# A change to a kernel

A Trainium2 kernel in raw Bass. Each change is traced through the code before it is run; then its result is given, and at the end why.

## The inputs

From the reference program:

~~~python
D_MODEL = 1024
BATCH = 1
SEQ = 512
DEPTH = 2
N_EVEN = (DEPTH + 1) // 2
N_ODD = DEPTH // 2
D_FF = 2816
MIX_WIDTH = D_MODEL
HALF = MIX_WIDTH // 2
CONV_WIDTH = 4
RG_WIDTH = HALF
RG_BLOCKS = 8
RG_BLK = RG_WIDTH // RG_BLOCKS
RG_C = 8.0
ML_HEADS = 4
ML_DH = HALF // ML_HEADS
ML_CHUNK = 64
ML_NORM_EPS = 1e-6
RK_WIDTH = HALF
RK_HEADS = 8
RK_DH = RK_WIDTH // RK_HEADS
RK_DECAY_LORA = 32
RK_A_LORA = 32
RK_G_LORA = 64
RK_NORM_EPS = 64e-5
GLA_HEADS = 4
GLA_DK = 64
GLA_DV = HALF // GLA_HEADS
GLA_GATE_LORA = 16
GLA_TAU = 16.0
GLA_CHUNK = 64
GLA_NORM_EPS = 1e-5
DEEPNORM_ALPHA = (2.0 * DEPTH) ** 0.25
DEEPNORM_BETA = (8.0 * DEPTH) ** -0.25
LN_EPS = 1e-5
EVEN_SIZES = (RG_WIDTH, RG_WIDTH, 2 * HALF, HALF, HALF, 2 * ML_HEADS)
EVEN_IN = sum(EVEN_SIZES)
RK_SIZES = (RK_WIDTH, RK_WIDTH, RK_WIDTH, RK_DECAY_LORA, RK_A_LORA, RK_G_LORA)
RK_IN = sum(RK_SIZES)
GLA_SIZES = (GLA_HEADS * GLA_DK, GLA_HEADS * GLA_DK, HALF, GLA_GATE_LORA, HALF)
GRID_W = 64
NA_KH = 8
def setup_inputs(seed=0):
    out = dict(first_inputs(seed))
    for name, value in second_inputs(seed + 1).items():
        if name != "x":
            out[name + "_2"] = value
    return out
def setup_inputs(seed=0):
    import zlib
    import numpy as np
    out = dict(_drawn_inputs(seed))
    spreads = {}
    factors = {'mem_norm_g_2': 2.716}
    for name, (base, spread) in spreads.items():
        noise = np.random.default_rng([zlib.crc32(name.encode()), seed]).standard_normal(out[name].shape)
        drawn = base * np.exp(spread * noise) if base else spread * noise
        out[name] = __import__('jax').numpy.asarray(drawn.astype(out[name].dtype))
    for name, factor in factors.items():
        out[name] = (out[name] * factor).astype(out[name].dtype)
    return out
~~~

## The kernel

This version passes the check below. Parts that the changes do not touch are left out, as marked.

~~~python
from contextlib import ExitStack, nullcontext
import numpy as np
import concourse.bass as bass
from concourse import mybir
from dataclasses import dataclass
F32 = mybir.dt.float32
F32R = mybir.dt.float32r
ALU = mybir.AluOpType
ACT = mybir.ActivationFunctionType
AX_X = mybir.AxisListType.X
P = 128
S = 512
# ... lines 13 to 35 left out
    def __init__(self, sem, base=PRIME):
        self.sem, self.base = sem, base
    def at(self, n):
        return self.base + n
# ... lines 40 to 62 left out
    at = 0
# ... lines 64 to 119 left out
    at, out = 0, {}
# ... lines 121 to 129 left out
        at = start[name]
# ... lines 131 to 170 left out
    def wait(self, n=None):
# ... lines 172 to 192 left out
def program(nc, t):
# ... lines 194 to 197 left out
    with ctx:
# ... lines 199 to 218 left out
        bank = [two_banks[:, 0:S], two_banks[:, S:]]
# ... lines 220 to 229 left out
        hi_ready, lo_ready, chunk_used = signal("hi_ready"), signal("lo_ready"), signal("chunk_used")
# ... lines 231 to 242 left out
        bank_free = [signal("bank_free0"), signal("bank_free1")]
        dve_chain, act_chain = signal("dve_chain"), signal("act_chain")
# ... lines 245 to 250 left out
        attended, h_ready, y_ready, pair_ready = (signal(n) for n in ("attended", "h_ready", "y_ready", "pair_ready"))
# ... lines 252 to 311 left out
        def linear(pe, out, s, at, kts, hi, lo, first=True, last=True, group=True):
# ... lines 313 to 329 left out
        def stage_block(joined=False):
            if not joined:
                blocks.close()
                open_block[0] = blocks.enter_context(nc.Block())
            return nullcontext(open_block[0])
        def quarter(w, q):
            return w.rearrange("p (v c) -> p v c", v=2)[:, :, 256 * q:256 * q + 256]
        with stage_block() as block:
# ... lines 338 to 511 left out
        def centre_vector(dve, n, scale, b, before=BEFORE, shift=SHIFT):
# ... lines 513 to 623 left out
        def swiglu(l, which):
# ... lines 625 to 628 left out
            with scope:
# ... lines 630 to 641 left out
                with stage_block(True) as block:
# ... lines 643 to 789 left out
        def mixer_out(l, begun, rest, ready):
# ... lines 791 to 794 left out
            with scope:
# ... lines 796 to 806 left out
                with stage_block(True) as block:
# ... lines 808 to 893 left out
                def at(kb, *shape, rows=P):
                    n = int(np.prod(shape))
                    ap = arena[0:rows, kb * 256:kb * 256 + n]
                    return ap.rearrange("p (a b) -> p a b", b=shape[-1])
# ... lines 898 to 905 left out
        def even_project(n0, at, U, QK, O, VT, fr, rate, ucol):
# ... lines 907 to 915 left out
            with stage_block(True) as block:
# ... lines 917 to 922 left out
                def _(pe):
                    def chunk(i, u):
                        s = (n0 + u) % 2
                        pe.wait_ge(lo_ready.sem, i * 2 + (PRIME + n0 + u + 1))
                        pe.wait_ge(bank_free[u].sem, bank_free[u].at(0) + i)
# ... lines 928 to 936 left out
                    def turn_v():
                        pe.wait_ge(bank_free[0].sem, bank_free[0].at(4))
# ... lines 939 to 960 left out
                def _(act):
                    ch = Chain(act, act_chain)
                    split = ahead(split_hi, act, n0, n, 1)
                    def leave(j, out, k, f):
# ... lines 965 to 967 left out
                        ins.then_inc(bank_free[j % 2].sem, 1)
# ... lines 969 to 977 left out
                    for j in range(n):
# ... lines 979 to 987 left out
                        elif j == GATES:
# ... lines 989 to 991 left out
                            ins.then_inc(bank_free[j % 2].sem, 1)
                            act.wait_ge(bank_free[j % 2].sem, bank_free[j % 2].at(j // 2 + 1))
# ... lines 994 to 1035 left out
                        elif j >= OO:
                            if j == OO:
                                silu(6)
                                silu(7)
                                act.wait_ge(y_ready.sem, y_ready.at(4))
                            leave(j, O, 2 * (j - OO), ACT.Sigmoid)
                @block.vector
                def _(dve):
                    ch = Chain(dve, dve_chain)
                    split = ahead(split_lo, dve, n0, n, 1)
                    def causal_conv(j, out, k, name, tiles, done):
# ... lines 1047 to 1056 left out
                                ins = dve.scalar_tensor_tensor(out=o, in0=b(v)[:, 0:S - d], scalar=w(v, i), in1=o,
                                                               op0=ALU.mult, op1=ALU.add)
                                ch.add(ins)
                        ch.wait()
                        dve.sem_inc(done.sem, 2)
                        dve.sem_inc(bank_free[j % 2].sem, 1)
                    def rg_scan(k):
                        dve.wait_ge(gates_ready.sem, gates_ready.at(12 + k + 1))
                        ch.add(dve.tensor_scalar(E[:, k, :], E[:, k, :], -1.0, 1.0, ALU.mult, ALU.add))
                        ch.add(dve.tensor_tensor(I[:, k, :], I[:, k, :], R[:, k, :], ALU.mult))
                        ch.wait()
                        ch.add(dve.tensor_tensor_scan(U[:, k, :], E[:, k, :], I[:, k, :], 0.0, ALU.mult, ALU.add))
                        dve.wait_ge(bank_free[0].sem, bank_free[0].at(3))
                        ch.wait()
                        dve.tensor_tensor(U[:, k, :], U[:, k, :], RG[:, k, :], ALU.mult).then_inc(y_ready.sem, 1)
                    lead_vector(dve, n0)
                    for j in range(n):
                        if j > 1:
                            split(j // 2, j % 2)
                        if j < GATES:
                            causal_conv(j, U, 2 * j, "rg_conv", 4, u_ready)
                        if j == 1:
                            lam = cols[:, col_at["rg_lambda"]:col_at["rg_lambda"] + 4]
                            ch.add(dve.tensor_scalar(rate[:, 4:8], lam, -1.0, 0.0, ALU.mult, ALU.max))
                            dve.wait_ge(decay_ready.sem, decay_ready.at(1))
                            ch.wait()
                            ch.add(dve.tensor_tensor(rate[:, 0:4], rate[:, 0:4], rate[:, 4:8], ALU.add))
                            ch.wait()
                            ch.add(dve.tensor_scalar(rate[:, 4:8], rate[:, 0:4], -8.0, None, ALU.mult))
                            ch.wait()
                            dve.tensor_scalar(rate[:, 0:4], rate[:, 0:4], 4.0, None, ALU.mult).then_inc(inflow_ready.sem, 1)
                        elif j == RGG:
                            ch.add(dve.memset(fr[:, 5, :], 1.0))
                            dve.wait_ge(rows_ready.sem, rows_ready.at(1))
                            ch.add(dve.tensor_scalar(rows[:, 1, :], rows[:, 1, :], 0.0, None, ALU.min))
                            ch.wait()
                            ch.add(dve.tensor_tensor(fr[:, 0, :], rows[:, 1, :], fr[:, 0, :], ALU.subtract))
                            ch.wait()
                            ch.add(dve.tensor_tensor_scan(fr[:, 1, :], fr[:, 5, :], fr[:, 0, :], 0.0, ALU.mult, ALU.add))
                            ch.wait()
                            dve.tensor_tensor(fr[:, 2, :], rows[:, 0, :], fr[:, 1, :], ALU.subtract).then_inc(frame_ready.sem, 1)
                            dve.wait_ge(frame_ready.sem, frame_ready.at(1))
                            ch.add(dve.tensor_tensor_scan(fr[:, 3, :], fr[:, 2, :], fr[:, 2, :], 0.0, ALU.max, ALU.max))
                            ch.wait()
                            ch.add(dve.tensor_tensor(fr[:, 4, :], fr[:, 1, :], fr[:, 3, :], ALU.add))
                        elif j == VV:
                            dve.wait_ge(gates_ready.sem, gates_ready.at(4))
                            for k in range(4):
                                ch.add(dve.tensor_tensor(I[:, k, :], I[:, k, :], U[:, k, :], ALU.mult))
                        elif j == VV + 1:
                            dve.wait_ge(gates_ready.sem, gates_ready.at(12))
                            for k in range(4):
                                ch.add(dve.tensor_scalar(E[:, k, :], E[:, k, :], 1.0, None, ALU.add))
                            ch.wait()
                            for k in range(4):
                                ch.add(dve.tensor_tensor(I[:, k, :], I[:, k, :], E[:, k, :], ALU.mult))
                            for k in range(4):
                                ins = dve.tensor_tensor(E[:, k, :], TH[:, k, :], E[:, k, :], ALU.mult)
                            ins.then_inc(centred.sem, 1)
                            dve.wait_ge(centred.sem, centred.at(1))
                        if QKK <= j < OO:
                            causal_conv(j, QK, 2 * (j - QKK), "ml_conv", 8, qk_ready)
                            if j < QKK + 2:
                                rg_scan(2 * (j - QKK))
                                rg_scan(2 * (j - QKK) + 1)
                @block.gpsimd
                def _(pool):
                    lead_pool(pool)
            loads.advance(16)
            end_stage(bank_free0=7, bank_free1=6, psum_ready=4, act_chain=4, decay_ready=1, gates_ready=16, inflow_ready=1,
                      y_ready=4, u_ready=4, qk_ready=8, rows_ready=1, frame_ready=1, centred=1, vt_psum=NS + 1, vt_ready=NS,
                      dve_chain=6 * 8 + 3 + 6 + 4 + 8 + 4 * 3, **lead_counts())
        def mlstm(at, U, QK, O, VT, fr, ucol):
            H4, ST = 4, S // P
            scale = float(P) ** -0.5
            W = [at(56 + 8 * m, ST, S) for m in range(2)]
            EM = at(88, 2, S)
            H = at(8, 2, S)
            sq, rs = at(32, 2, S), at(36, 2, S)
            def span(st):
# ... lines 1137 to 1143 stand in the diff
                        pe.wait_ge(weight_arg.sem, weight_arg.at(h))
                        pe.wait_ge(floor_ready.sem, floor_ready.at(h))
                        pe.matmul(bank[6][:, :], const[f"pick{h}"][0:4], fr[:, 3, :], start=True, stop=True)
                        pe.matmul(bank[7][:, :], const[f"pick{h}"][0:4], fr[:, 4, :], start=True, stop=True)\
                            .then_inc(psum_ready.sem, 1)
                    def scores(h):
                        pe.wait_ge(inflow_ready.sem, inflow_ready.at(ST * h))
                        for st in range(ST):
                            mm = pe.matmul(score_at(st), QK[:, 4 + h, st * P:(st + 1) * P], QK[:, h, span(st)],
                                           start=True, stop=True)
                        mm.then_inc(score_ready.sem, 1)
                    def sums(h):
                        pe.wait_ge(h_ready.sem, h_ready.at(h))
                        for st in range(ST):
                            pe.wait_ge(masked.sem, masked.at(ST * h + st + 1))
                            pe.matmul(bank[4][:, span(st)], VT[:, st, h * P:(h + 1) * P], W[h % 2][:, st, span(st)],
                                      start=st == 0, stop=st == ST - 1)
                            mm = pe.matmul(bank[5][:, span(st)], const["ones"], W[h % 2][:, st, span(st)],
                                           start=st == 0, stop=st == ST - 1)
                        mm.then_inc(attended.sem, 1)
                    def mean(h):
                        pe.wait_ge(h_ready.sem, h_ready.at(h + 1))
                        pe.wait_ge(scale_ready.sem, scale_ready.at(2 * h - 1))
                        pe.matmul(bank[3][:, :], const["mean_p"], H[:, h % 2, :], start=True, stop=True).then_inc(mean_ready.sem, 1)
# ... lines 1168 to 1174 stand in the diff
                            mean(h - 1)
                        if h + 1 < H4:
                            frame(h + 1)
                        if h == H4:
                            pe.wait_ge(split_ready.sem, split_ready.at(4))
                            part_of_output(pe, c_next[0], 1, range(0, 4), True)
                        if h < H4:
                            sums(h)
                        if h:
                            variance(h - 1)
                        if h + 1 < H4:
                            scores(h + 1)
                        if h == H4 - 1:
                            pe.wait_ge(lo_ready.sem, PRIME + c_next[0] + 1)
                            pe.wait_ge(split_ready.sem, split_ready.at(4))
                            part_of_output(pe, c_next[0], 0, range(0, 4), True)
                @block.scalar
                def _(act):
                    def weights(h):
                        act.wait_ge(psum_ready.sem, psum_ready.at(h + 1))
                        act.wait_ge(h_ready.sem, h_ready.at(h - 1))
                        act.activation(EM[:, h % 2, :], bank[7][:, :], ACT.Exp, scale=-1.0).then_inc(floor_ready.sem, 1)
                        act.wait_ge(weight_arg.sem, weight_arg.at(h + 1))
                        for st in range(ST):
                            w = W[h % 2][:, st, span(st)]
                            ins = act.activation(w, w, ACT.Exp, scale=-1.0)
                        ins.then_inc(weight_ready.sem, 1)
                    def over_den(h):
                        e = EM[:, h % 2, :]
                        act.wait_ge(gates_ready.sem, gates_ready.at(h + 1))
                        act.activation(e, e, ACT.Ln).then_inc(decay_ready.sem, 1)
                        act.wait_ge(decay_ready.sem, decay_ready.at(2 * h + 1))
                        act.activation(e, e, ACT.Exp, scale=-1.0).then_inc(decay_ready.sem, 1)
                    def square(h):
                        act.wait_ge(centred.sem, centred.at(h + 1))
                        act.wait_ge(square_used.sem, square_used.at(h - 1))
                        act.activation(sq[:, h % 2, :], H[:, h % 2, :], ACT.Square).then_inc(square_ready.sem, 1)
                    def factor(h):
                        r = rs[:, h % 2, :]
                        act.wait_ge(square_used.sem, square_used.at(h + 1))
                        act.wait_ge(y_ready.sem, y_ready.at(h - 1))
                        act.activation(r, bank[3][:, :], ACT.Ln, bias=col("eps_ml")).then_inc(scale_ready.sem, 1)
                        act.wait_ge(scale_ready.sem, scale_ready.at(2 * h + 1))
                        act.activation(r, r, ACT.Exp, scale=-0.5).then_inc(scale_ready.sem, 1)
                    def round_y(h):
# ... lines 1220 to 1225 stand in the diff
                    for h in range(H4 + 1):
                        if h:
                            square(h - 1)
                        if h + 1 < H4:
                            weights(h + 1)
                        if h < H4:
                            over_den(h)
                        if h:
                            factor(h - 1)
                            round_y(h - 1)
                @block.vector
                def _(dve):
                    ch = Chain(dve, dve_chain)
                    def weight_args(h):
                        dve.wait_ge(psum_ready.sem, psum_ready.at(h + 1))
                        dve.wait_ge(attended.sem, attended.at(h - 1))
                        for st in range(ST):
                            ins = dve.tensor_scalar(W[h % 2][:, st, span(st)], bank[6][:, span(st)],
                                                    ucol[:, st * 4 + h:st * 4 + h + 1], 0.0, ALU.subtract, ALU.max)
                        ins.then_inc(weight_arg.sem, 1)
                    def weigh(h):
                        dve.wait_ge(score_ready.sem, score_ready.at(h + 1))
                        dve.wait_ge(weight_ready.sem, weight_ready.at(h + 1))
                        for st in range(ST):
                            w = W[h % 2][:, st, span(st)]
                            dve.scalar_tensor_tensor(out=w, in0=score_at(st), scalar=scale, in1=w, op0=ALU.mult, op1=ALU.mult)\
                                .then_inc(inflow_ready.sem, 1)
                    def denominator(h):
                        e = EM[:, h % 2, :]
                        dve.wait_ge(attended.sem, attended.at(h + 1))
                        dve.wait_ge(floor_ready.sem, floor_ready.at(h + 1))
                        ch.add(dve.tensor_tensor(e, bank[5][:, :], e, ALU.max))
                        ch.wait()
                        dve.scalar_tensor_tensor(out=e, in0=bank[5][:, :], scalar=-1.0, in1=e, op0=ALU.mult,
                                                 op1=ALU.max).then_inc(gates_ready.sem, 1)
                    def divide(h):
                        dve.wait_ge(decay_ready.sem, decay_ready.at(2 * h + 2))
                        dve.wait_ge(rest_ready.sem, rest_ready.at(h - 1))
                        dve.tensor_tensor(H[:, h % 2, :], bank[4][:, :], EM[:, h % 2, :], ALU.mult).then_inc(h_ready.sem, 1)
                    def centre(h):
                        hb = H[:, h % 2, :]
                        dve.wait_ge(mean_ready.sem, mean_ready.at(h + 1))
                        dve.tensor_tensor(hb, hb, bank[3][:, :], ALU.subtract).then_inc(centred.sem, 1)
                    def gate(h):
                        hb = H[:, h % 2, :]
                        dve.wait_ge(scale_ready.sem, scale_ready.at(2 * h + 2))
                        ch.add(dve.scalar_tensor_tensor(out=hb, in0=hb, scalar=col("ml_norm_g", h), in1=rs[:, h % 2, :],
                                                        op0=ALU.mult, op1=ALU.mult))
                        ch.wait()
                        dve.tensor_tensor(hb, hb, O[:, h, :], ALU.mult).then_inc(y_ready.sem, 1)
                    weight_args(0)
                    for h in range(H4 + 1):
                        if h < H4:
                            weigh(h)
                        if h:
                            centre(h - 1)
                        if h + 1 < H4:
                            weight_args(h + 1)
                        if h < H4:
                            denominator(h)
                            divide(h)
                        if h:
                            gate(h - 1)
                @block.gpsimd
                def _(pool):
                    for h in range(H4 + 1):
                        if h < H4:
                            for st in range(ST):
                                pool.wait_ge(inflow_ready.sem, inflow_ready.at(ST * h + st + 1))
                                d = W[h % 2][:, st, st * P:(st + 1) * P]
                                pool.affine_select(out=d, in_=d, pattern=[[1, P]], compare_op=ALU.is_ge, fill=0.0,
                                                   base=0, channel_multiplier=-1).then_inc(masked.sem, 1)
                            pool.wait_ge(x_ready.sem, x_ready.at(h + 1))
                            pool.tensor_tensor(x_lo[:, h, :], U[:, h, :], x_hi[:, h, :].bitcast(F32), ALU.subtract)\
                                .then_inc(split_ready.sem, 1)
                        if h:
                            pool.wait_ge(rounded.sem, rounded.at(h))
                            pool.tensor_tensor(x_lo[:, 3 + h, :], H[:, (h - 1) % 2, :], x_hi[:, 3 + h, :].bitcast(F32),
                                               ALU.subtract).then_inc(rest_ready.sem, 1)
            end_stage(psum_ready=H4, score_ready=H4, weight_arg=H4, weight_ready=H4, inflow_ready=ST * H4, floor_ready=H4,
                      masked=ST * H4, attended=H4, gates_ready=H4, decay_ready=2 * H4, h_ready=H4, mean_ready=H4, centred=H4,
                      square_ready=H4, square_used=H4, scale_ready=2 * H4, y_ready=H4, rounded=H4, x_ready=4, rest_ready=H4,
                      split_ready=4, dve_chain=2 * H4)
# ... lines 1309 to 1313 left out
                def at(kb, *shape, rows=P):
                    n = int(np.prod(shape))
                    ap = arena[0:rows, int(kb * 256):int(kb * 256) + n]
                    return ap if len(shape) == 1 else ap.rearrange("p (a b) -> p a b", b=shape[1])
# ... lines 1318 to 1325 left out
        def gla(n0, at, RK, one_less, OG, lora, scan_reset):
# ... lines 1327 to 1345 left out
            with stage_block(True) as block:
# ... lines 1347 to 1357 left out
                def _(pe):
                    def first_tile(j):
                        i, u, s = j // 2, j % 2, (n0 + j) % 2
                        pe.wait_ge(lo_ready.sem, PRIME + n0 + j + 1)
                        pe.wait_ge(bank_free[u].sem, bank_free[u].at(i))
# ... lines 1363 to 1368 left out
                    def gates():
                        pe.wait_ge(loads_done, loads.at(48))
                        pe.wait_ge(bank_free[0].sem, bank_free[0].at(1))
# ... lines 1372 to 1374 left out
                    def turn_v(b):
                        if b >= 2:
                            pe.wait_ge(gates_ready.sem, gates_ready.at(1))
                        pe.wait_ge(bank_free[0].sem, bank_free[0].at(2))
                        pe.wait_ge(bank_free[1].sem, bank_free[1].at(2))
# ... lines 1380 to 1451 left out
                def _(act):
                    ch = Chain(act, act_chain)
                    split = ahead(split_hi, act, n0, n, 1)
                    def leave(j):
# ... lines 1456 to 1463 left out
                        ins.then_inc(bank_free[j % 2].sem, 1)
# ... lines 1465 to 1509 left out
                def _(dve):
                    ch = Chain(dve, dve_chain)
# ... lines 1512 to 1518 left out
                    def shift(j):
# ... lines 1520 to 1530 left out
                        last.then_inc((bank_free[j % 2] if j else product_ready).sem, 1)
# ... lines 1532 to 1551 left out
                    for j in range(n):
# ... lines 1553 to 1571 left out
                        elif j == 4:
# ... lines 1573 to 1580 left out
                            dve.wait_ge(bank_free[0].sem, bank_free[0].at(3))
# ... lines 1582 to 1596 left out
            end_stage(bank_free0=6, bank_free1=5, product_ready=1, psum_ready=1, vt_psum=NB + 2, decay_ready=3,
                      vt_ready=NB + 2, score_ready=2, qk_ready=2, masked=2, state_ready=2 * NC, attended=H4, act_chain=2,
                      gates_ready=5, frame_ready=2, dve_chain=2 + 13 + 3, **lead_counts())
# ... lines 1600 to 1639 left out
        def rwkv_features(n0, at, RK, one_less, KD, BI, BV, GO, last, masks, kappa, lora, reset):
# ... lines 1641 to 1650 left out
            with stage_block() as block:
# ... lines 1652 to 1759 left out
                def _(dve):
                    ch = Chain(dve, dve_chain)
# ... lines 1762 to 1808 left out
            end_stage(rows_ready=4, gates_ready=4, psum_ready=4, square_ready=4, square_used=4, product_ready=4,
                      attended=4, h_ready=4, scale_ready=8, scaled=4, frame_ready=4, decay_ready=4, r_scaled=4, rest_ready=4, gate_psum=2, mem_scaled=KT, kv_used=MEMORY_AHEAD, dve_chain=4 * 3, act_chain=4 * 2)
        def rwkv_solve(at, KD, BI, BD, low, OG, GO):
# ... lines 1812 to 1830 left out
            with stage_block() as block:
                @block.sync
                def _(sp):
                    for ks, out in squares:
                        sp.dma_start(out, t["mem"][:, ks, :].rearrange("p k m -> p (k m)")).then_inc(mem_loaded, 16)
                    sp.wait_ge(dve_chain.sem, dve_chain.at(1))
# ... lines 1837 to 1918 left out
                def _(act):
# ... lines 1920 to 1924 left out
                    def factor(h):
                        r = rs[:, h % 2, :]
                        act.wait_ge(square_used.sem, square_used.at(h + 1))
                        act.wait_ge(y_ready.sem, y_ready.at(h - 1))
# ... lines 1929 to 1931 left out
                    def gain(h):
                        act.wait_ge(y_ready.sem, y_ready.at(h + 1))
# ... lines 1934 to 1948 left out
                    def memory_factor():
                        act.wait_ge(mean_ready.sem, mean_ready.at(H4 + 1))
                        act.wait_ge(y_ready.sem, y_ready.at(H4 - 1))
# ... lines 1952 to 1997 left out
                def _(pool):
                    for h in range(H4 + 1):
                        if h < H4:
# ... lines 2001 to 2003 left out
                            pool.tensor_tensor(OG[:, h, :], OG[:, h, :], GO[:, h, :], ALU.mult).then_inc(y_ready.sem, 1)
# ... lines 2005 to 2007 left out
                    pool.wait_ge(y_ready.sem, y_ready.at(H4))
                    pool.memset(BD[:, :, 0:C], 0.0).then_inc(pool_zero.sem, 1)
                @block.vector
                def _(dve):
                    ch = Chain(dve, dve_chain)
# ... lines 2013 to 2048 left out
            end_stage(mem_squared=3, z_ready=1, kv_used=KV - MEMORY_AHEAD, kv_values=DEPTH, kv_keys=DEPTH, pool_zero=1, inverse_ready=2, corner_ready=NB, corner_psum=4, corner_copied=2, masked=2 * NB, score_ready=2 * NB, columns_zero=1, dve_chain=2 + 2 * (C - 1), mean_ready=H4 + 2, centred=H4,
                      square_ready=H4, square_used=H4, scale_ready=2 * H4 + 2, y_ready=H4, h_ready=H4, rounded=H4, rest_ready=H4)
        def rwkv_chunks(at, RK, KD, BI, BV, BD, last, strict, incl, half_centre, lora):
# ... lines 2052 to 2074 left out
            with stage_block() as block:
                @block.tensor
                def _(pe):
# ... lines 2078 to 2118 left out
                    def front(b):
                        turn(b, 3)
                        pe.wait_ge(y_ready.sem, y_ready.at(b))
# ... lines 2122 to 2209 left out
                def _(act):
# ... lines 2211 to 2214 left out
                    def leave(b):
# ... lines 2216 to 2219 left out
                        ins.then_inc(y_ready.sem, 1)
                    def square(b):
                        act.wait_ge(y_ready.sem, y_ready.at(b + 1))
# ... lines 2223 to 2299 left out
                def _(dve):
                    ch = Chain(dve, dve_chain)
# ... lines 2302 to 2353 left out
            end_stage(y_ready=NB, score_ready=3 * NB, vt_psum=4 * NB, decay_ready=2 * NB, vt_ready=4 * NB,
# ... lines 2355 to 2357 left out
                      split_ready=NB, dve_chain=8 * NB)
# ... lines 2359 to 2365 left out
        def next_vector(dve, work, gain, l, acc, n0):
# ... lines 2367 to 2375 left out
            def gained(t, k):
                z = work[:, k, halves[t]]
                dve.scalar_tensor_tensor(out=z, in0=z, scalar=of_next(nb.gain, nb.layer, k), in1=FACTOR[:, halves[t]],
                                         op0=ALU.mult, op1=ALU.mult).then_inc(y_ready.sem, 1)
            def residual(t, k):
                x = X[:, k, halves[t]]
                dve.wait_ge(y_ready.sem, y_ready.at(t * KT + k + 1))
# ... lines 2383 to 2511 left out
        def next_counts(more=True):
# ... lines 2513 to 2518 left out
            else:
                counts["y_ready"] = n
# ... lines 2521 to 2610 left out
        def project_qkv(l, n0, n, Q, KM, VM, work, factor):
# ... lines 2612 to 2615 left out
            with stage_block(True) as block:
# ... lines 2617 to 2630 left out
                def _(pe):
                    def chunk(i, u, b, apart=False):
                        s = (n0 + u) % 2
                        pe.wait_ge(lo_ready.sem, i * 2 + (PRIME + n0 + u + 1))
                        if not apart:
                            pe.wait_ge(bank_free[u].sem, bank_free[u].at(0) + i)
# ... lines 2637 to 2655 left out
                def _(dve):
                    split = ahead(split_lo, dve, n0, n, 1)
                    next_vector(dve, work, "g_pre_mix_2", l, acc, n0)
                    for j in range(n):
# ... lines 2660 to 2670 left out
                        ins.then_inc(bank_free[j % 2].sem, 1)
# ... lines 2672 to 2677 left out
        def attend(l, Q, KM, VM, o_hi, o_lo, work, factor):
# ... lines 2679 to 2708 left out
            with ExitStack() as scope:
# ... lines 2710 to 2743 left out
                with stage_block() as block:
                    @block.sync
                    def _(sp):
# ... lines 2747 to 2751 left out
                        for j in range(2 * NP - 2):
                            at_chunk(fetch, sp, b0 + j + 4)
                            if j == 1:
                                sp.wait_ge(y_ready.sem, y_ready.at(3))
# ... lines 2756 to 2902 left out
                    def _(act):
# ... lines 2904 to 2936 left out
                        def round_(n):
                            act.wait_ge(y_ready.sem, y_ready.at(n + 1))
# ... lines 2939 to 2984 left out
                    def _(dve):
                        ch = Chain(dve, dve_chain)
# ... lines 2987 to 3063 left out
                        def join(n):
# ... lines 3065 to 3067 left out
                            dve.tensor_tensor(mg[:, v, :], mg[:, v, :], rest[:, v, :], ALU.add).then_inc(y_ready.sem, 1)
# ... lines 3069 to 3137 left out
                end_stage(vt_psum=NT, vt_ready=NT, score_ready=2 * NU, psum_ready=NU, u_ready=N2, masked=N2, attended=N2,
                          top_ready=2 * N2, weight_ready=2 * N2, scaled=2 * N2, y_ready=KT, o_rounded=N2,
                          o_ready=N2, gate_psum=3 * KT // 2, gates_ready=3 * KT, act_ready=KT, branch_ready=NP, rounded=KT,
                          split_ready=KT, frame_ready=NP - 1, pair_ready=KT, state_ready=KT, h_ready=KT, dve_chain=2 * N2, **FINISH)
                post[0] = nb
        def conv_ffn(l, work):
# ... lines 3144 to 3146 left out
            with ExitStack() as scope:
# ... lines 3148 to 3160 left out
                with stage_block(True) as block:
# ... lines 3162 to 3331 left out
        def finish(work):
            nb = post[0]
            with stage_block(True) as block:
# ... lines 3335 to 3370 left out
        at = 64 * (b % 2)
# ... lines 3372 to 3382 left out
        at = np.broadcast_to(kr - r + 7, seen.shape), np.where(seen, key - col + 15, 0)
# ... lines 3384 to 3422 left out
~~~

## The check

Each version is built for the chip and then run in the instruction-level simulator with its race detector on. The run must end, and the outputs must be finite and agree with the reference within bounds. A version can fail by a data race, a semaphore race, a deadlock, NaN or inf, wrong values, a read of memory that it has not written, or a refusal by the build. The simulator fills memory that was never written with NaN and refuses most reads of bytes that still belong to an earlier tile. The race detector takes semaphore waits and drains, with what follows from them, as order. Queue order serves between TensorE's matmuls and transposes, except in the row-tile case below; on another engine it does not order a compute instruction's write after an earlier compute instruction's read, whatever the distance. It also counts as data races, when nothing orders them, two engines on one PSUM bank and 32-partition quadrant, reads included; two matmuls from different row tiles of one tiling mode into one bank and quadrant; and two Pool instructions in which different Q7 cores both read or both write the same 16 partitions, the cores being counted from each operand's start partition. A wait on an engine's compute instruction covers its earlier compute instructions. Most reads of SBUF or PSUM bytes last written under another tensor's name are refused, padding included.

## Change 1, to the kernel above

~~~diff
--- before.py
+++ after.py
@@ -1137,7 +1137,7 @@
                 return slice(st * P, S)
             def score_at(st):
                 return bank[min(st, 2)][:, span(st)] if st < 3 else bank[2][:, 0:P]
-            with stage_block() as block:
+            with stage_block(True) as block:
                 @block.tensor
                 def _(pe):
                     def frame(h):
@@ -1168,7 +1168,10 @@
                     def variance(h):
                         pe.wait_ge(square_ready.sem, square_ready.at(h + 1))
                         pe.matmul(bank[3][:, :], const["mean_p"], sq[:, h % 2, :], start=True, stop=True).then_inc(square_used.sem, 1)
+                    pe.wait_ge(dve_chain.sem, dve_chain.at(0))
                     frame(0)
+                    for u in range(2):
+                        pe.wait_ge(bank_free[u].sem, bank_free[u].at(0))
                     scores(0)
                     for h in range(H4 + 1):
                         if h:
@@ -1220,6 +1223,8 @@
                         act.wait_ge(y_ready.sem, y_ready.at(h + 1))
                         act.activation(x_hi[:, 4 + h, :], H[:, h % 2, :], ACT.Copy).then_inc(rounded.sem, 1)
                     act.preload_act_table_set(LOG_EXP)
+                    act.wait_ge(y_ready.sem, y_ready.at(0))
+                    act.wait_ge(dve_chain.sem, dve_chain.at(0))
                     weights(0)
                     for k in range(4):
                         act.activation(x_hi[:, k, :], U[:, k, :], ACT.Copy).then_inc(x_ready.sem, 1)
~~~

### Trace

1. The hunks in order.
- `stage_block()` becomes `stage_block(True)` in `mlstm`. The previous block is not closed, so `even_project` (itself joined) and `mlstm` share one block with no boundary between them.
- PE gains `dve_chain.at(0)` before `frame(0)` (banks 6, 7) and `bank_free[u].at(0)`, u = 0, 1, before `scores(0)` (banks 0 to 2).
- ACT gains `y_ready.at(0)` and `dve_chain.at(0)` before `weights(0)` (EM, W, then x_hi).

2. Are the `at(0)` values reachable? `at(n)` is base + n. `end_stage` lists dve_chain = 48+3+6+4+8+12 = 81. The visible adds give 3 at j == 1, 6 at RGG, 4 at VV, 8 at VV+1 and 3 in each of four `rg_scan` calls; six `causal_conv` calls carry the 48. `bank_free` totals 7+6 = 13 chunks. The widths 512, 512, 1024, 512, 512 and the gates give 2+2+4+2+2+1 = 13, with OO at j = 11, 12. All are producers of the first stage, and none waits on an `mlstm` instruction in a printed line. No cycle appears.

3. Could later increments meet the new waits? The first `dve_chain` increment of `mlstm` is in `denominator(0)`, after `attended`, which PE raises after both its waits. It also needs `masked`, hence `weigh(0)`, hence ACT's `weight_ready`, after ACT's waits. The first new `y_ready` is in `gate(0)`, later still. `bank_free` has no increment in `mlstm`. Thresholds are met only by old increments.

4. Reused semaphores. `gates_ready` is raised by ACT before and DVE now; DVE waited for `gates_ready.at(12 + k + 1)` with k = 3, so all 16 old ones precede DVE's next. `inflow_ready`, `centred` and `y_ready` remain DVE's; `psum_ready` keeps PE as its visible producer in `mlstm`; `decay_ready` is raised by ACT in `mlstm`, its earlier value having been waited for by DVE. No mixing is found.

5. `frame(0)` reads `fr[:, 3, :]` and `fr[:, 4, :]`, written by DVE adds at RGG. `pe.wait_ge(dve_chain.sem, dve_chain.at(0))` closes both. For banks 6 and 7, does an ACT reader survive from the first stage? Gate evacuations precede `gates_ready` 16, which DVE consumed in `rg_scan(3)` before its last adds at j = 10. The transposes counted in `vt_psum` have their banks in omitted lines; this cannot be decided from print.

6. `scores(0)` writes banks 0 to 2 and reads QK. `silu(6)` and `silu(7)` are issued on ACT before `leave(11)` and `leave(12)`, whose increments are the last of `bank_free`. Those waits cover ACT's QK writes and the last bank reads. VT is read later in `sums(0)`; no DVE line writes VT, and if its copies are in the omitted ACT branches before OO, the same wait covers them.

7. DVE has no new wait. First trip: `weight_args(0)` waits `psum_ready.at(1)`, raised by `frame(0)` after `dve_chain` 81. W[0] is 4·512·4 = 8 KiB at 56. Old DVE readers there precede the last chain increments of `causal_conv` at j = 10, so the wait covers them. `ucol` is read here too; its writer is in omitted lines, and if that is ACT, only an earlier ACT-to-DVE or ACT-to-PE edge orders it. This stays the weakest place, without a printed contradiction.

8. ACT overwrites x_hi, read by the old chunk matmuls. Before that, `weights(0)` waits `psum_ready` from a matmul issued after chunk 12. The Trainium skill's TensorE page has matmuls start and complete in program order, so those reads are finished. EM at 88 and the U reads follow `dve_chain.at(0)` and `y_ready.at(0)`. Pool's x_lo write waits `inflow_ready`, downstream of the same matmul, and `x_ready`.

9. Middle and last trips: h = 2 uses W[0] again after `attended.at(1)`, behind `sums(0)`. H, sq and rs start after `attended` or later, behind both PE waits. `part_of_output` at h = 3 and 4 waits `split_ready.at(4)`; its `lo_ready` target is unchanged. Nothing there depends on the removed boundary alone.

10. Weighing: every printed hand-over is closed. The riskiest access is `weight_args(0)` on W[0], closed by `psum_ready.at(h + 1)` behind PE's `dve_chain.at(0)`. A race on `ucol` or banks 6 and 7 is the remaining possibility, resting on unseen lines. The forecast is a pass, with a data race as the alternative.

Verdict before the run: it passes the check (chance of passing: 66 in 100).

### Result

The version passed the check.

## Why change 1 passed

A near version failed with a data race:

~~~text
PsumBankConflict: PSUM bank conflict (core 0): PE WRITE(bank2) and the earlier Activation READ(bank2) both use PSUM bank 2, partitions 0-31, and nothing orders them: the earlier instruction is Activation instruction #204 and engine PE is only synchronized with Activation instructions through #201.
Prior Instruction I-2426 : ACT Activation wait:S[chunk_used]>=54 out=[dt.float32@even_arena_set+10240:[[23808, 128], [1, 512]]] in=[dt.float32@bank2_set:[[512, 128], [1, 512]], 0, 1, 0] func=ActivationFunctionType.Sigmoid 
[cut]
~~~

From that version to this one:

~~~diff
--- before.py
+++ after.py
@@ -1169,5 +1169,8 @@
                         pe.wait_ge(square_ready.sem, square_ready.at(h + 1))
                         pe.matmul(bank[3][:, :], const["mean_p"], sq[:, h % 2, :], start=True, stop=True).then_inc(square_used.sem, 1)
+                    pe.wait_ge(dve_chain.sem, dve_chain.at(0))
                     frame(0)
+                    for u in range(2):
+                        pe.wait_ge(bank_free[u].sem, bank_free[u].at(0))
                     scores(0)
                     for h in range(H4 + 1):
@@ -1221,4 +1224,6 @@
                         act.activation(x_hi[:, 4 + h, :], H[:, h % 2, :], ACT.Copy).then_inc(rounded.sem, 1)
                     act.preload_act_table_set(LOG_EXP)
+                    act.wait_ge(y_ready.sem, y_ready.at(0))
+                    act.wait_ge(dve_chain.sem, dve_chain.at(0))
                     weights(0)
                     for k in range(4):
~~~

With `stage_block(True)`, no block boundary separates the projection from `mlstm`. The place most exposed is PSUM: `scores(0)` writes `score_at(st)`, and both st = 2 and st = 3 land in `bank[2]`. Scalar-engine evacuations may still be reading that bank.

In `even_project`, chunk (i, u) waits `bank_free[u].at(0) + i`. The last two chunks, j = 11 and j = 12, therefore wait only for evacuations through j = 9 and j = 10. No later chunk waits for the evacuations of j = 11 and j = 12, which the `j >= OO` branch issues as `leave(j, O, ..., ACT.Sigmoid)`.

The near version's message fits this: an earlier Activation `READ(bank2)` with `func=ActivationFunctionType.Sigmoid`, instruction #204, while PE is synchronized only through #201. The PE write is likely the `scores(0)` matmul; the shown text does not name it.

The added loop over `bank_free[u].at(0)` requires all 7 and 6 increments, so both final evacuations are covered. `dve_chain.at(0)` alone would not serve, since the vector chain waits for neither `leave`. What it alone would give was not run.

The deciding rule comes from the message, and the Trainium skill's PSUM page agrees: two engines must not meet on one bank and quadrant, reads included, and the chip does not arbitrate. The pass itself proves nothing about the chip.

The trace in hindsight. The forecast was right. Step 6 decided it: the `bank_free` waits cover "the last bank reads", which is the pair named by the near version's message. The recounts hold: 81 chain increments, 13 chunks, OO at j = 11 and 12, W[0] of 8 KiB.

Step 10 ranked `weight_args(0)` on W[0] as riskiest, while the near run broke on bank 2. Steps 5, 6 and 7 rested partly on omitted lines, for banks 6 and 7, the VT copies and the writer of `ucol`; step 4 did so for the old producers of `gates_ready` and `psum_ready`. The pass settles those doubts for the checker.

To carry over. When a block boundary is removed and the next stage reuses PSUM banks, check that the first matmul into each bank waits for the previous stage's last evacuations, because per-chunk waits reach only the evacuations before the last chunks.
